# Retuned schedule tables of the hybrid DiT step: loads, weight preparation, conditioning dots, head post-processing, attention jobs and MLP placement

A Trainium2 kernel in Tile, reviewed for correctness before it was run.

## The reference

~~~python
import jax, jax.numpy as jnp
from jax import lax
import numpy as np
D_MODEL = 2048
BATCH = 1
SEQ = 128
DEPTH = 1
DEC_BATCH = 1
DEC_SEQ = 128
PAST_LEN = 128
GRID_W = 64
HEAD_DIM = 128
A_HEADS = 8
A_KV_HEADS = 2
A_GROUP = A_HEADS // A_KV_HEADS
A_WINDOW = 128
BLOCK = 128
B_HEADS = 8
NA_ROWS_MAX = 8
NA_COLS = 16
D_FF = 4 * D_MODEL
ROPE_THETA = 10000.0
EPS = 1e-6
NEG = -1e30
Q_BLOCK = 128
A_Q = A_HEADS * HEAD_DIM
A_KV = A_KV_HEADS * HEAD_DIM
B_QKV = B_HEADS * HEAD_DIM
SPLIT_POINTS = (A_Q, A_Q + A_KV, A_Q + 2 * A_KV, A_Q + 2 * A_KV + B_QKV,
                A_Q + 2 * A_KV + 2 * B_QKV, A_Q + 2 * A_KV + 3 * B_QKV,
                A_Q + 2 * A_KV + 3 * B_QKV + D_MODEL)
IN_WIDTH = A_Q + 2 * A_KV + 3 * B_QKV + 2 * D_MODEL
SCALE = HEAD_DIM ** -0.5
kernel_name = "hybrid_dit_window_gqa_natten_prefix_step"
def rms_norm(x, w):
    xf = x.astype(jnp.float32)
    y = xf * lax.rsqrt(jnp.mean(xf * xf, axis=-1, keepdims=True) + EPS)
    return (y * w.astype(jnp.float32)).astype(x.dtype)
def ada_mod(cvec, w_ada, b_ada):
    m = jax.nn.silu(cvec) @ w_ada + b_ada
    return jnp.split(m, 6, axis=-1)
def softmax_sink(logits, sink_col):
    if sink_col is None:
        return jax.nn.softmax(logits, axis=-1)
    full = jnp.concatenate([logits, jnp.broadcast_to(sink_col, logits.shape[:-1] + (1,)).astype(jnp.float32)], axis=-1)
    return jax.nn.softmax(full, axis=-1)[..., :-1]
def axial_rope(x, T):
    n_freq = HEAD_DIM // 4
    pos = jnp.arange(T)
    row = (pos // GRID_W).astype(jnp.float32)
    col = (pos % GRID_W).astype(jnp.float32)
    inv = ROPE_THETA ** (-jnp.arange(n_freq, dtype=jnp.float32) / n_freq)
    shape = (T,) + (1,) * (x.ndim - 3) + (n_freq,)
    xf = x.astype(jnp.float32)
    xr, xc = jnp.split(xf, 2, axis=-1)
    def rot(xh, ang):
        cos = jnp.cos(ang).reshape(shape)
        sin = jnp.sin(ang).reshape(shape)
        x1, x2 = jnp.split(xh, 2, axis=-1)
        return jnp.concatenate([x1 * cos - x2 * sin, x1 * sin + x2 * cos], axis=-1)
    out = jnp.concatenate([rot(xr, row[:, None] * inv), rot(xc, col[:, None] * inv)], axis=-1)
    return out.astype(x.dtype)
def project_heads(h, w_in, q_norm_a, k_norm_a, q_norm_b, k_norm_b):
    B, T, _ = h.shape
    p = h @ w_in
    qa, ka, va, qb, kb, vb, ga, gb = jnp.split(p, SPLIT_POINTS, axis=-1)
    qa = rms_norm(qa.reshape(B, T, A_KV_HEADS, A_GROUP, HEAD_DIM), q_norm_a)
    ka = rms_norm(ka.reshape(B, T, A_KV_HEADS, HEAD_DIM), k_norm_a)
    va = va.reshape(B, T, A_KV_HEADS, HEAD_DIM)
    qb = rms_norm(qb.reshape(B, T, B_HEADS, HEAD_DIM), q_norm_b)
    kb = rms_norm(kb.reshape(B, T, B_HEADS, HEAD_DIM), k_norm_b)
    vb = vb.reshape(B, T, B_HEADS, HEAD_DIM)
    return qa, ka, va, qb, kb, vb, ga, gb
def merge_branches(oa, ob, ga, gb, w_br_a, w_br_b, w_out):
    B, T = oa.shape[:2]
    ya = oa.reshape(B, T, A_Q) @ w_br_a
    yb = ob.reshape(B, T, B_QKV) @ w_br_b
    return (jax.nn.sigmoid(ga) * ya + jax.nn.sigmoid(gb) * yb) @ w_out
def sq_relu_mlp(h, w_up, w_down):
    return jnp.square(jax.nn.relu(h @ w_up)) @ w_down
def context_attention(q, k, v, sink):
    B, S, Hk, G, D = q.shape
    nb = S // Q_BLOCK
    qb = jnp.moveaxis(q.reshape(B, nb, Q_BLOCK, Hk, G, D), 1, 0)
    sink_col = None if sink is None else sink[None, :, :, None, None]
    def one_block(qblk):
        lg = jnp.einsum("bqhgd,bkhd->bhgqk", qblk, k).astype(jnp.float32) * SCALE
        pr = softmax_sink(lg, sink_col)
        return jnp.einsum("bhgqk,bkhd->bqhgd", pr.astype(v.dtype), v)
    out = lax.map(one_block, qb)
    return jnp.moveaxis(out, 0, 1).reshape(B, S, Hk, G, D)
def latent_window_attention(q, k, v, kc, vc, sink):
    B, T, Hk, G, D = q.shape
    nb = T // BLOCK
    qb = q.reshape(B, nb, BLOCK, Hk, G, D)
    def band(t):
        tp = jnp.pad(t, ((0, 0), (BLOCK, BLOCK), (0, 0), (0, 0)))
        tb = tp.reshape(B, nb + 2, BLOCK, Hk, D)
        return jnp.concatenate([tb[:, :-2], tb[:, 1:-1], tb[:, 2:]], axis=2)
    kband, vband = band(k), band(v)
    qpos = jnp.arange(nb)[:, None] * BLOCK + jnp.arange(BLOCK)[None, :]
    kpos = (jnp.arange(nb)[:, None] - 1) * BLOCK + jnp.arange(3 * BLOCK)[None, :]
    valid = ((kpos[:, None, :] >= 0) & (kpos[:, None, :] < T)
             & (jnp.abs(qpos[:, :, None] - kpos[:, None, :]) <= A_WINDOW))
    lg_loc = jnp.einsum("bnqhgd,bnkhd->bnhgqk", qb, kband).astype(jnp.float32) * SCALE
    lg_loc = jnp.where(valid[None, :, None, None], lg_loc, NEG)
    lg_ctx = jnp.einsum("bnqhgd,bchd->bnhgqc", qb, kc).astype(jnp.float32) * SCALE
    pr = softmax_sink(jnp.concatenate([lg_loc, lg_ctx], axis=-1), sink[None, None, :, :, None, None])
    p_loc = pr[..., :3 * BLOCK].astype(v.dtype)
    p_ctx = pr[..., 3 * BLOCK:].astype(v.dtype)
    out = (jnp.einsum("bnhgqk,bnkhd->bnqhgd", p_loc, vband)
           + jnp.einsum("bnhgqc,bchd->bnqhgd", p_ctx, vc))
    return out.reshape(B, T, Hk, G, D)
def latent_neighbourhood_attention(q, k, v, kc, vc, rpb):
    B, T, H, D = q.shape
    rows = T // GRID_W
    kr = min(NA_ROWS_MAX, rows)
    r = jnp.arange(rows)
    col = jnp.arange(GRID_W)
    rstart = jnp.clip(r - kr // 2, 0, rows - kr)
    row_idx = rstart[:, None] + jnp.arange(kr)[None, :]
    cstart = jnp.clip(col - NA_COLS // 2, 0, GRID_W - NA_COLS)
    K = kr * GRID_W
    qg = q.reshape(B, rows, GRID_W, H, D)
    kg = k.reshape(B, rows, GRID_W, H, D)[:, row_idx].reshape(B, rows, K, H, D)
    vg = v.reshape(B, rows, GRID_W, H, D)[:, row_idx].reshape(B, rows, K, H, D)
    key_row = jnp.broadcast_to(row_idx[:, :, None], (rows, kr, GRID_W)).reshape(rows, K)
    key_col = jnp.tile(col, kr)
    valid = (key_col[None, :] >= cstart[:, None]) & (key_col[None, :] < cstart[:, None] + NA_COLS)
    dr = key_row[:, None, :] - r[:, None, None] + NA_ROWS_MAX - 1
    dc = jnp.clip(key_col[None, :] - col[:, None] + NA_COLS - 1, 0, 2 * NA_COLS - 2)
    bias = rpb[:, dr, dc].astype(jnp.float32)
    lg_loc = jnp.einsum("brwhd,brkhd->bhrwk", qg, kg).astype(jnp.float32) * SCALE + bias[None]
    lg_loc = jnp.where(valid[None, None, None], lg_loc, NEG)
    lg_ctx = jnp.einsum("brwhd,bchd->bhrwc", qg, kc).astype(jnp.float32) * SCALE
    pr = jax.nn.softmax(jnp.concatenate([lg_loc, lg_ctx], axis=-1), axis=-1)
    p_loc = pr[..., :K].astype(v.dtype)
    p_ctx = pr[..., K:].astype(v.dtype)
    out = (jnp.einsum("bhrwk,brkhd->brwhd", p_loc, vg)
           + jnp.einsum("bhrwc,bchd->brwhd", p_ctx, vc))
    return out.reshape(B, T, H, D)
def setup_inputs(seed: int = 0) -> dict:
    key = jax.random.key(seed)
    ks = jax.random.split(key, 24)
    f32 = jnp.float32
    def nrm(k, shape, scale):
        return jax.random.normal(k, shape, f32) * scale
    return {
        "x_prompt": nrm(ks[0], (BATCH, SEQ, D_MODEL), 1.0),
        "x_sample": nrm(ks[1], (DEC_BATCH, DEC_SEQ, D_MODEL), 1.0),
        "cache_a_k": nrm(ks[2], (DEC_BATCH, DEPTH, PAST_LEN, A_KV_HEADS, HEAD_DIM), 1.0),
        "cache_a_v": nrm(ks[3], (DEC_BATCH, DEPTH, PAST_LEN, A_KV_HEADS, HEAD_DIM), 1.0),
        "cache_b_k": nrm(ks[4], (DEC_BATCH, DEPTH, PAST_LEN, B_HEADS, HEAD_DIM), 1.0),
        "cache_b_v": nrm(ks[5], (DEC_BATCH, DEPTH, PAST_LEN, B_HEADS, HEAD_DIM), 1.0),
        "c": nrm(ks[6], (DEC_BATCH, D_MODEL), 1.0),
        "c_ctx": nrm(ks[7], (D_MODEL,), 1.0),
        "norm1_w": 1.0 + nrm(ks[8], (DEPTH, D_MODEL), 0.01),
        "norm2_w": 1.0 + nrm(ks[9], (DEPTH, D_MODEL), 0.01),
        "w_ada": nrm(ks[10], (DEPTH, D_MODEL, 6 * D_MODEL), D_MODEL ** -0.5),
        "b_ada": nrm(ks[11], (DEPTH, 6 * D_MODEL), 0.01),
        "w_in": nrm(ks[12], (DEPTH, D_MODEL, IN_WIDTH), D_MODEL ** -0.5),
        "q_norm_a": 1.0 + nrm(ks[13], (DEPTH, HEAD_DIM), 0.01),
        "k_norm_a": 1.0 + nrm(ks[14], (DEPTH, HEAD_DIM), 0.01),
        "q_norm_b": 1.0 + nrm(ks[15], (DEPTH, HEAD_DIM), 0.01),
        "k_norm_b": 1.0 + nrm(ks[16], (DEPTH, HEAD_DIM), 0.01),
        "sink_a": nrm(ks[17], (DEPTH, A_HEADS), 0.5),
        "rpb_b": nrm(ks[18], (DEPTH, B_HEADS, 2 * NA_ROWS_MAX - 1, 2 * NA_COLS - 1), 0.1),
        "w_br_a": nrm(ks[19], (DEPTH, A_Q, D_MODEL), A_Q ** -0.5),
        "w_br_b": nrm(ks[20], (DEPTH, B_QKV, D_MODEL), B_QKV ** -0.5),
        "w_out": nrm(ks[21], (DEPTH, D_MODEL, D_MODEL), D_MODEL ** -0.5),
        "w_up": nrm(ks[22], (DEPTH, D_MODEL, D_FF), D_MODEL ** -0.5),
        "w_down": nrm(ks[23], (DEPTH, D_FF, D_MODEL), D_FF ** -0.5),
    }
def reference(x_prompt, x_sample, cache_a_k, cache_a_v, cache_b_k, cache_b_v, c, c_ctx,
              norm1_w, norm2_w, w_ada, b_ada, w_in, q_norm_a, k_norm_a, q_norm_b, k_norm_b,
              sink_a, rpb_b, w_br_a, w_br_b, w_out, w_up, w_down):
    xp = x_prompt
    new_ak, new_av, new_bk, new_bv = [], [], [], []
    for l in range(DEPTH):
        sh1, sc1, g1, sh2, sc2, g2 = ada_mod(c_ctx[None, None, :], w_ada[l], b_ada[l])
        h = rms_norm(xp, norm1_w[l]) * (1 + sc1) + sh1
        qa, ka, va, qb, kb, vb, ga, gb = project_heads(h, w_in[l], q_norm_a[l], k_norm_a[l],
                                                        q_norm_b[l], k_norm_b[l])
        sink = sink_a[l].reshape(A_KV_HEADS, A_GROUP)
        oa = context_attention(qa, ka, va, sink)
        ob = context_attention(qb[:, :, :, None, :], kb, vb, None)
        xp = xp + g1 * merge_branches(oa, ob, ga, gb, w_br_a[l], w_br_b[l], w_out[l])
        h2 = rms_norm(xp, norm2_w[l]) * (1 + sc2) + sh2
        xp = xp + g2 * sq_relu_mlp(h2, w_up[l], w_down[l])
        new_ak.append(ka)
        new_av.append(va)
        new_bk.append(kb)
        new_bv.append(vb)
    y_prompt = xp
    new_a_k = jnp.stack(new_ak, axis=1)
    new_a_v = jnp.stack(new_av, axis=1)
    new_b_k = jnp.stack(new_bk, axis=1)
    new_b_v = jnp.stack(new_bv, axis=1)
    xs = x_sample
    T = xs.shape[1]
    for l in range(DEPTH):
        sh1, sc1, g1, sh2, sc2, g2 = ada_mod(c[:, None, :], w_ada[l], b_ada[l])
        h = rms_norm(xs, norm1_w[l]) * (1 + sc1) + sh1
        qa, ka, va, qb, kb, vb, ga, gb = project_heads(h, w_in[l], q_norm_a[l], k_norm_a[l],
                                                        q_norm_b[l], k_norm_b[l])
        qa = axial_rope(qa, T)
        ka = axial_rope(ka, T)
        sink = sink_a[l].reshape(A_KV_HEADS, A_GROUP)
        oa = latent_window_attention(qa, ka, va, cache_a_k[:, l], cache_a_v[:, l], sink)
        ob = latent_neighbourhood_attention(qb, kb, vb, cache_b_k[:, l], cache_b_v[:, l], rpb_b[l])
        xs = xs + g1 * merge_branches(oa, ob, ga, gb, w_br_a[l], w_br_b[l], w_out[l])
        h2 = rms_norm(xs, norm2_w[l]) * (1 + sc2) + sh2
        xs = xs + g2 * sq_relu_mlp(h2, w_up[l], w_down[l])
    y_sample = xs
    return (y_prompt, y_sample, new_a_k, new_a_v, new_b_k, new_b_v)
_drawn_inputs = setup_inputs
def setup_inputs(seed=0):
    import zlib
    import numpy as np
    out = dict(_drawn_inputs(seed))
    spreads = {}
    factors = {'cache_a_k': 2.736,
     'norm1_w': 6.395,
     'norm2_w': 32.191,
     'b_ada': 3.235,
     'q_norm_a': 8.0,
     'k_norm_a': 5.731,
     'q_norm_b': 8.0,
     'k_norm_b': 5.521,
     'sink_a': 8.0,
     'rpb_b': 8.0,
     'cache_a_v': 8.0,
     'cache_b_k': 8.0,
     'cache_b_v': 8.0}
    for name, (base, spread) in spreads.items():
        noise = np.random.default_rng([zlib.crc32(name.encode()), seed]).standard_normal(out[name].shape)
        drawn = base * np.exp(spread * noise) if base else spread * noise
        out[name] = __import__('jax').numpy.asarray(drawn.astype(out[name].dtype))
    for name, factor in factors.items():
        out[name] = (out[name] * factor).astype(out[name].dtype)
    return out
~~~

## The kernel before

This version passed the check below.

Parts that the change does not touch are left out, as marked.

~~~python
from contextlib import ExitStack
import numpy as np
import concourse.bass as bass
import concourse.tile as tile
from concourse import mybir
from concourse._compat import with_exitstack
from concourse.masks import make_identity
F32 = mybir.dt.float32
F32R = mybir.dt.float32r
BF16 = mybir.dt.bfloat16
U16 = mybir.dt.uint16
AF = mybir.ActivationFunctionType
OP = mybir.AluOpType
AX = mybir.AxisListType
P = 128
D = 2048
KC = D // P
HD = 128
NH = 8
GRID_W = 64
NA_COLS = 16
DFF = 8192
EPS = 1e-6
NEG = -1e30
SCALE = HD ** -0.5
PIECES = [[2 * i, 2 * i + 1] for i in range(8)]
GEN = 54
LOAD = 4
FB_DVE = 0
FB1 = 12
H_AT = 41
DOTS1 = [17, 18, 19, 20, 23, 27, 30, 32, 34, 34, 37, 37, 37, 38, 40, 40]
CHUNKS = [2, 2, 2, 4, 6]
NFAST = 8
FAST = {1: (0, 1, 2, 3, 4, 5, 6, 7), 2: (0, 1, 2, 3, 4, 5, 6, 7), 3: (0, 1, 2, 3, 4, 5, 6, 7), 4: (0, 1, 2, 3, 4, 5, 6, 7), 5: (0, 1, 2, 3, 4, 5, 6, 7), 6: (0, 1, 2, 3, 4, 5, 6, 7), 7: (0, 1, 2, 3, 4, 5, 6, 7)}
SUM_BACK = 8
AWAY = [('gB', 0), ('gB', 3), ('gA', 1), ('gB', 1)]
GATE_BACK = 6
SEED_IN = {3: -1, 4: 0}
SEED_N = (1, 2, 3)
HIA = "400113522030440010420200211110041100202342333511313676025142910360060641102322362041732050474443682205452062200032820224629062315003111414070500976030200410286111101410103521135315988144422268052013234215110312255442160307562054430203330210545004238042167505321522284902561121152165643251531160042415120233311010195947134000150023303050471204603303006301576353710211000102412202064225021157350095662144463328110022460421202415391110501235501003758335040521"
JOIN_LO = 0
SEED_AT = 3
LATE = [1, 0, 0]
ROW_AT = [6, 6, 6, 4]
DIRECT = (3,)
LO_DMA = [65, 78, 82, 89, 90, 97, 99, 103, 105, 109, 113, 118, 122, 125, 141, 146, 150, 170, 182, 184, 189, 193, 194, 196, 202, 215, 216, 220, 222, 224, 226, 228, 230, 232, 238, 247, 248, 269, 272, 294, 298, 300, 303, 309, 328, 338, 352, 354, 376, 390, 392, 398, 399, 406, 407, 420, 431, 436, 445, 447, 451]
LO_AHEAD = 2
LOOK = "201030020035025405142323030245135354011214137362491212041535093423042754859620300402041012313236531311421203443144061246112128187513017476163632564999259773731801465750013661168848661827834090919546344371337434033545002662210234540407562242135206142954500200001023915249624706601633350385477610001204138781468387721002171042202401112872117811005006092419040302377977597925546584031245938350522520100172045570726245100025524210143089095350024456001691233623"
RUN = "328227518050231121144111709387020728060092362401441523322508028890024905240221262081468056967314124032144123317353846253680271553300344376618737766031351795278993407793148800759894946056577304835177333290979741846228908972957849188464299610895723874271786923016218151989093198696454849962798795657040649968987568790079369692475230790287495994088976030037138588303766904811996927796839679381766599808978599311762855830218718487347417467973408283570633407067"
CONST_AT = [48, 54, 79, 82, 103, 89]
ADA_AT = [None, 5, 13, 21, 24, 38]
XS_AT = {1: 4, 2: 2, 3: 24}
POST = {('kvA', 0): [62, 66, 75], ('qA', 0): [52, 57, 65], ('qA', 1): [68, 72, 77], ('kB', 0): [68, 77, 82], ('qB', 0): [76, 79, 92], ('kB', 1): [81, 100, 103], ('qB', 1): [80, 95, 100]}
JOBS = [[82, 85, 88, 94, 104], [85, 85, 86, 95, 114], [79, 89, 94, 105, 113], [88, 97, 105, 106, 112], [105, 105, 108, 111, 126], [105, 105, 107, 111, 125], [106, 107, 119, 125, 126], [114, 114, 118, 121, 125]]
SS_AT = [74, 74, 128, 139]
T_AT = [3, 4]
PREP_IN = [5, 7]
DOTS = [45, 45, 46, 49, 51, 52, 54, 58, 59, 60, 60, 61, 63, 64, 66, 70, 71, 72, 73, 76, 76, 78, 79, 80, 80, 83, 83, 85, 86, 87, 88, 91, 95, 96, 96, 97, 99, 101, 102, 102, 102, 102, 105, 107, 108, 108, 109, 109, 111, 112, 114, 115, 119, 120, 121, 121, 123, 123, 126, 126, 133, 133, 133, 134, 134, 136, 137, 137, 139, 140, 141, 142, 146, 147, 148, 149, 156, 157, 158, 158, 159, 159, 172, 174, 174, 175, 175, 175, 180, 181, 181, 185, 185, 185, 186, 186]
DOTS2 = [233, 236, 238, 240, 269, 273, 295, 305, 329, 331, 336, 365, 370, 393, 394, 396, 423, 426, 427, 429, 432, 435, 435, 436, 439, 440, 441, 442, 443, 444, 444, 445]
STAT_AT = [3, 0, -1, 8]
U_AT = [[[3, 3, 4, 6, 8, 19, 21, 22, 24], [14, 14, 15, 15, 16, 20, 22, 30, 30]], [[2, 2, 7, 11, 16, 18, 20, 29, 30], [6, 13, 13, 13, 14, 25, 26, 30, 30]], [[8, 9, 10, 10, 10, 15, 25, 30, 30], [12, 20, 20, 20, 21, 28, 33, 33, 33]], [[7, 7, 7, 8, 9, 10, 11, 11, 15], [4, 4, 5, 5, 6, 8, 19, 26, 31]], [[-1, 5, 7, 9, 11, 17, 21, 29, 30], [2, 2, 2, 2, 3, 23, 31, 31, 32]], [[-1, 4, 6, 8, 12, 26, 28, 29, 29], [8, 9, 9, 11, 11, 20, 26, 32, 32]], [[0, 3, 9, 9, 9, 11, 11, 11, 12], [0, 0, 5, 9, 9, 13, 13, 14, 16]]]
XLO_IN = True
STAY = [(3, 1), (3, 2), (5, 2), (5, 3)]
TL_DMA = [2, 3]
M_TE = (3,)
M_AT = [4, 6, 8]
FLIP = 2
P_UP = [3, 1]
T_UP = [7, 17]
COL = {"qA": 0, "kvA": 1024, "qB": 1536, "kB": 2560, "vB": 3584, "gA": 4608, "gB": 6656}
@with_exitstack
def tile_hybrid_step(ctx: ExitStack, tc: tile.TileContext, a):
    nc = tc.nc
    ctx.enter_context(tc.manual_schedule())
    cp = ctx.enter_context(tc.tile_pool(name="consts", bufs=1))
    gp = ctx.enter_context(tc.tile_pool(name="gen", bufs=GEN))
    sp = ctx.enter_context(tc.tile_pool(name="small", bufs=6))
    pacc = ctx.enter_context(tc.tile_pool(name="pacc", bufs=4, space=bass.MemoryType.PSUM))
    paux = ctx.enter_context(tc.tile_pool(name="paux", bufs=4, space=bass.MemoryType.PSUM))
    dp = ctx.enter_context(tc.tile_pool(name="dram", bufs=1, space=bass.MemoryType.DRAM))
    act, dve, pe, pool, sync = nc.scalar, nc.vector, nc.tensor, nc.gpsimd, nc.sync
    def G(name, dt=F32):
        return gp.tile([P, 1024], dt, name=name, tag="g")
    def SM(n, name):
        return sp.tile([P, 8], F32, name=name, tag="s", bufs=14)[:, :n]
    def bank(name, pool_=None):
        return (pool_ or paux).tile([P, 512], F32, name=name, tag="b")
    def copy(out, in_):
        act.activation(out, in_, AF.Copy)
    def split(hi, lo, full):
        copy(hi, full)
        dve.tensor_tensor(lo, full, hi.bitcast(F32), op=OP.subtract)
    cols = cp.tile([P, 164], F32, name="cols")
    act.dma_start(cols, a["cols"])
    early = [G("early0"), G("early1")]
    crow = early[1][0:2 * KC, 512:768].rearrange("p (a f) -> p a f", a=2)
    act.dma_start(crow[:, 0, :], a["crow"].rearrange("s (k f) -> (s k) f", f=P))
    silu = dp.tile([2 * KC, P], F32, name="silu")
    xnT = [G(f"xnT{g}").rearrange("p (k s t) -> p k s t", k=4, s=2) for g in range(4)]
    for g in range(4):
        sync.dma_start(xnT[g].rearrange("p k s t -> p (k s t)"), a["xT"][g])
    baT = cols[:, 32:128].rearrange("p (a k) -> p a k", k=KC)
    nwT = cols[:, 128:160].rearrange("p (a k) -> p a k", k=KC)
    qkw = cols[:, 160:164]
    wm = G("wm", BF16)[:, 0:512]
    dve.memset(wm, 0.0)
    ps_warm = bank("ps_warm", pacc)
    def warm(n):
        for _ in range(n):
            pe.matmul(ps_warm, wm[:, 0:P], wm, start=True, stop=True)
    onef = early[0][:, 896:1024]
    dve.memset(onef, 1.0)
    pw = cp.tile([P, 16], F32, name="pw")
    pool.memset(pw, -0.5)
    cpad = early[1][:, 0:512].rearrange("p (k m) -> p k m", m=32)
    pool.memset(cpad, 0.0)
    ident = cp.tile([P, P], F32, name="ident")
    make_identity(nc, ident)
    two = cp.tile([P, 2], F32, name="inv")
    inv, epsc = two[:, 0:1], two[:, 1:2]
    pool.memset(inv, 1.0 / (32 * D))
    pool.memset(epsc, HD * EPS)
    first = SM(1, "first")
    act.activation(first, pw[:, 0:1], AF.Sigmoid)
    def rsqrt(out, in_):
        pool.tensor_tensor(out, in_, pw[:, :in_.shape[-1]], op=OP.pow)
    warm(9)
    ps_ss = bank("ps_ss")
    def square_x(g):
        sq = G("sq")
        full = xnT[g].rearrange("p k s t -> p (k s t)")
        act.activation(sq[:, 0:512], full[:, 0:512], AF.Square)
        dve.tensor_tensor(sq[:, 512:1024], full[:, 512:1024], full[:, 512:1024], op=OP.mult)
        for k in range(4):
            pe.matmul(ps_ss[32 * k:32 * k + 32, 0:256], onef[:, 0:32], sq[:, 256 * k:256 * k + 256],
                      start=g == 0, stop=g == 3, tile_position=(0, 32 * k))
    square_x(0)
    sg = early[1][:, 768:800]
    act.activation(sg, cols[:, 0:32], AF.Sigmoid)
    dve.tensor_tensor(cpad[:, :, 0:2].rearrange("p k s -> p s k"),
                      cols[:, 0:32].rearrange("p (s k) -> p s k", s=2),
                      sg.rearrange("p (s k) -> p s k", s=2), op=OP.mult)
    for g in range(1, 4):
        warm(2)
        square_x(g)
    act.activation(crow[:, 1, :], crow[:, 0, :], AF.Sigmoid)
    pool.tensor_tensor(crow[:, 1, :], crow[:, 0, :], crow[:, 1, :], op=OP.mult)
    pool.dma_start(silu, crow[:, 1, :])
    r = SM(2, "r")
    rt = early[0][:, 0:512]
    rD, rB = rt[:, 0:256].rearrange("p (s t) -> p s t", s=2), rt[:, 256:512]
    def stat_tok():
        ss = G("ss")[:, 0:256]
        copy(ss, ps_ss[:, 0:256])
        for s in range(2):
            pe.matmul(ps_ss[:, 256 + s:257 + s], ss[:, s * P:s * P + P], inv, start=True, stop=True)
        dve.tensor_scalar(r, ps_ss[:, 256:258], EPS, None, op0=OP.add)
        pool.tensor_tensor(r, r, pw[:, 0:2], op=OP.pow)
        for s in range(2):
            dve.tensor_scalar(rD[:, s, :], ident, r[:, s:s + 1], None, op0=OP.mult)
    def stat_all():
        ps_r = bank("ps_r")[:, 0:256]
        pe.matmul(ps_r, onef, rD.rearrange("p s t -> p (s t)"), start=True, stop=True)
        copy(rB, ps_r)
    def x_scale(g, k0=0, k1=4):
        v = xnT[g][:, k0:k1].rearrange("p k s t -> p k (s t)")
        dve.tensor_tensor(v, v, rB.unsqueeze(1).to_broadcast([P, k1 - k0, 256]), op=OP.mult)
    def wsrc(w, k0, c0):
        return w[k0 // 2, c0 // 512]
    wsteps = []
    cal = {}
    def at(i, fn):
        cal.setdefault(i, []).append(fn)
    pre = {}
    loads = []
    def load_at(i, fn):
        loads.append((i, len(loads), fn))
    def add_step(src, mm, key, half=0):
        st = {"half": half, "mm": mm, "key": key, "i": len(wsteps), "src": src}
        wsteps.append(st)
        def load():
            if st.pop("load", None):
                st["raw"] = G("raw")
                sync.dma_start(st["raw"], src)
        st["load"] = load
        load_at(st["i"] - LOAD, load)
    def add_w(w, k0, c0, mm, key):
        for half in range(2):
            add_step(wsrc(w, k0 + 2 * half, c0), mm, key, half)
    def prep_hi(st):
        st["hi"] = G("wH", F32R)
        copy(st["hi"], st["raw"])
    def prep_lo(st, k):
        if k == 0:
            st["lo"] = G("wL", F32R)
        c = slice(512 * k, 512 * k + 512)
        dve.tensor_tensor(st["lo"][:, c], st["raw"][:, c], st["hi"].bitcast(F32)[:, c], op=OP.subtract)
    def prep_a(st):
        if "load" in st:
            st["load"]()
        if "prep" in st:
            if "prep_a" in st:
                st.pop("prep_a")()
        elif "hi" not in st:
            prep_hi(st)
    def prep_b(st):
        if "prep" in st:
            st.pop("prep")()
            return
        if "lo" not in st:
            st["lo"] = G("wL", F32R)
            dve.tensor_tensor(st["lo"], st["raw"], st["hi"].bitcast(F32), op=OP.subtract)
        st.pop("raw")
        st["hl"] = tuple(st.pop(n).rearrange("p (k n) -> p k n", k=2) for n in ("hi", "lo"))
    def minus_plus(lo, hi, src):
        act.activation(lo, hi.bitcast(F32), AF.Copy, scale=-1.0)
        pool.dma_start(lo, src.bitcast(F32R), accum_op=OP.add)
    def lo_dma(st):
        if "lo_dma" in st:
            st.pop("lo_dma")(st)
            return
        if "hi" not in st:
            prep_hi(st)
        st["lo"] = G("wL", F32R)
        minus_plus(st["lo"], st["hi"], st["src"])
    prep_next = [0, 0]
    def prep_to(end, hi_ahead=1):
        for q, (ahead, fn) in enumerate(((hi_ahead, prep_a), (0, prep_b))):
            while prep_next[q] < min(len(wsteps), end + ahead):
                fn(wsteps[prep_next[q]])
                prep_next[q] += 1
    by_dma = sorted(LO_DMA)
    def run():
        loads.sort(key=lambda x: x[:2])
        for st in wsteps:
            while loads and loads[0][0] <= st["i"] + int(RUN[st["i"]]):
                loads.pop(0)[2]()
            for j in sorted(j for j in pre if j <= st["i"]):
                for fn in pre.pop(j):
                    fn()
            to = st["i"] + int(LOOK[st["i"]]) + 1
            while by_dma and by_dma[0] < to + LO_AHEAD:
                prep_to(by_dma[0] - LO_AHEAD)
                if "load" in wsteps[by_dma[0]]:
                    wsteps[by_dma[0]]["load"]()
                lo_dma(wsteps[by_dma.pop(0)])
            prep_to(to, int(HIA[st["i"]]))
            st["mm"](st)
            st["hl"] = None
            st["mm"] = None
            for fn in cal.pop(st["i"], []):
                fn()
    def mm3(acc, stat, st, first, last, seeded=False):
        wh, wl = st["hl"]
        for k in range(2):
            kk = 2 * st["half"] + k
            for tb in range(2):
                sh, sl = stat(kk, tb)
                f, l = first and k == 0 and not seeded, last and k == 1
                kw = {"skip_group_check": True} if seeded else {}
                pe.matmul(acc[tb], sh, wh[:, k, :], start=f, stop=False, **kw)
                pe.matmul(acc[tb], sh, wl[:, k, :], start=False, stop=False, **kw)
                pe.matmul(acc[tb], sl, wh[:, k, :], start=False, stop=l, **kw)
    def pair_load(box, nsub, fb):
        for q in range(4):
            box[fb, q] = G("araw")
            sync.dma_start(box[fb, q], a["w_pair"][nsub, fb][:, 1024 * q:1024 * q + 1024])
    def pair_mm_q(box, j, fb, q, alone=False):
        if j == 0 and q == 0:
# ... lines 271 to 298 left out
    for n in range(2):
        mod[n] = (cp.tile([P, KC, 2], F32, name=f"shT{n}"), cp.tile([P, KC, 2], F32, name=f"scT{n}"))
    hH, hL = [None] * 4, [None] * 4
    def make_h(k0, nk):
        shT, scT = mod[0]
# ... lines 304 to 318 left out
    w_in = a["w_in"]
    first_units = [("qA", 0), ("qA", 1), ("kvA", 0), ("qB", 0), ("qB", 1), ("kB", 0), ("kB", 1), ("vB", 0), ("vB", 1)]
    late_units = []
    nf = len(first_units)
# ... lines 323 to 328 left out
    def seed(box, src):
        box["acc"] = [bank("acc", pacc) for _ in range(2)]
        for tb in range(2):
            copy(box["acc"][tb], src[:, tb, :])
    def start_steps(u, k0, nk, held, hold, seed_step=None):
        box = {}
        seeded = seed_step is not None
        def mm(st, kt):
            if kt == 0 and not seeded:
# ... lines 338 to 368 left out
    def mod_pair(f):
        box, k0 = {}, 2 * f
        i = ADA_AT[f]
        for j in range(2):
            load_at(i, lambda j=j: pair_load(box, 0, k0 + j))
# ... lines 374 to 378 left out
    for f in range(1, FB1 // 2):
        mod_pair(f)
    for g, i in XS_AT.items():
        at(i, lambda g=g: x_scale(g))
    k0 = 0
    order, ends = list(first_units), len(CHUNKS) - 1
    for c, nk in enumerate(CHUNKS):
# ... lines 386 to 389 left out
        for j, u in enumerate(order):
            seed_step = len(wsteps) - nk // 2 + SEED_IN[c] if c in SEED_IN and j >= 2 else None
            start_steps(u, k0, nk, c > 0 and j < 2, c < ends and j >= nf - 2, seed_step)
        order = order[-2:] + order[:-2]
        k0 += nk
    def begin():
        sts, mb, accs = wsteps[:3], ({}, {}), {}
        halves = [slice(512 * k, 512 * k + 512) for k in range(2)]
        for k in range(2):
            pair_load(mb[k], 0, k)
            for st in sts:
                if k == 0:
                    st.pop("load")
                    st["raw"], st["mm"], st["prep"] = G("raw"), lambda st: None, lambda: None
                sync.dma_start(st["raw"][:, halves[k]], st["src"][:, halves[k]])
        loads.sort(key=lambda x: x[:2])
# ... lines 406 to 465 left out
    begin()
    def unit(w, c0, ktiles, stat, evac, key, seed_from=None, late=0):
        box = {}
        n = len(ktiles)
# ... lines 470 to 493 left out
    def unit_gate(u):
        def evac(acc):
# ... lines 496 to 498 left out
            if u in AWAY:
                gate_mem[u] = dp.tile([P, 1024], F32, name=f"gm_{u[0]}{u[1]}")
# ... lines 501 to 512 left out
    def load_consts():
# ... lines 514 to 518 left out
        sk = cp.tile([P, 2, NH], F32, name="sink")
        sync.dma_start(sk[:, 0, :], a["sink_a"][0].partition_broadcast(P))
        K2["rc"], K2["w3"], K2["sk"] = rc, wb, sk
    def make_consts():
        rc, wb, sk = (K2.pop(n) for n in ("rc", "w3", "sk"))
        dve.tensor_scalar(wb, wb, float(HD) ** 0.5, None, op0=OP.mult)
        dve.tensor_scalar(qkw, qkw, float(HD) ** 0.5, None, op0=OP.mult)
        K2["wb"] = {"kvA": wb[:, 1, :], "kB": wb[:, 2, :]}
        for n, name in enumerate(("qA", "kvA")):
            t = rt[:, 256 * n:256 * n + 256].rearrange("p (a b c) -> p a b c", a=2, b=4)
            w4 = wb[:, n, :].rearrange("p (b c) -> p b c", c=32)
# ... lines 530 to 532 left out
            K2["rope", name] = t
        dve.tensor_scalar(sk[:, 1, :], sk[:, 0, :], -1.0, None, op0=OP.mult)
        K2["sink"], K2["nsink"] = sk[:, 0, :], sk[:, 1, :]
    def load_caches():
# ... lines 537 to 559 left out
    s0 = len([st for st in wsteps if st["key"] in first_units])
    load_at(CONST_AT[0], load_consts)
    at(CONST_AT[1], make_consts)
    load_at(CONST_AT[2], load_caches)
    load_at(CONST_AT[3], load_bias)
    for r in range(2):
        at(CONST_AT[4 + r], lambda r=r: mask_bias(r))
    T = {}
    qk = {}
# ... lines 569 to 579 left out
    def qk_apply(u, nh):
# ... lines 581 to 583 left out
        for s in range(2):
            for h in range(nh):
                act.activation(x4[:, s, h, :], x4[:, s, h, :], AF.Copy, scale=r[:, s * nh + h:s * nh + h + 1])
        if name in ("kvA", "kB"):
            dve.tensor_tensor(x4[:, 0], x4[:, 0], K2["wb"][name].unsqueeze(1).to_broadcast([P, nh, HD]), op=OP.mult)
        if name in ("qA", "kvA"):
            rc = K2["rope", name]
            y = x4[:, 1].rearrange("p h (b c) -> p h b c", c=32)
# ... lines 592 to 597 left out
            dve.tensor_tensor(x4[:, 1], x4[:, 1], sq[:, 0], op=OP.add)
        if name == "kvA":
            pool.dma_start(a["new_a_k"][0, 0].rearrange("t h d -> t (h d)"), raw[:, 0, 0:256])
            pool.dma_start(a["new_a_v"][0, 0].rearrange("t h d -> t (h d)"), raw[:, 0, 256:512])
        if name == "kB":
            pool.dma_start(a["new_b_k"][0, 0, :, 4 * u[1]:4 * u[1] + 4, :].rearrange("t h d -> t (h d)"), raw[:, 0, :])
    def qk_T(u, nh):
        x4 = units[u].rearrange("p s (h d) -> p s h d", d=HD)
        t = G(f"T_{u[0]}{u[1]}").rearrange("p (s h d) -> p s h d", s=2, d=HD)
        for s in range(2):
            ps = bank("ps_qT")
            for h in range(nh):
                pe.transpose(ps[:, h * P:(h + 1) * P], x4[:, s, h, :], ident)
            w = {"qA": (0, None), "qB": (2, 2), "kB": (None, 3)}.get(u[0], (None, None))[s]
            dst = t[:, s, 0:nh, :].rearrange("p h d -> p (h d)")
            if w is None:
                copy(dst, ps[:, 0:nh * P])
            else:
# ... lines 616 to 619 left out
    def qk_planes(u, nh):
        pl = gp.tile([P, 2048], U16, name=f"pl{u[0]}{u[1]}", tag="g")[:, 0:512 * nh]
# ... lines 622 to 627 left out
    def qk_flip(u, nh):
        pl = qk[u]
        qk[u] = gp.tile([P, 2048], U16, name=f"pT{u[0]}{u[1]}", tag="g")[:, 0:512 * nh]
        sync.dma_start_transpose(qk[u].rearrange("p (j t) -> p j t", t=P), pl)
    def qk_join(u, nh):
        T[u] = G(f"T_{u[0]}{u[1]}")[:, 0:256 * nh].rearrange("p (s h d) -> p s h d", s=2, d=HD)
        full = T[u].rearrange("p s h d -> p (s h d)")
        copy(full.bitcast(U16).rearrange("p (c e) -> p e c", e=2), qk.pop(u).rearrange("p (e c) -> p e c", e=2))
        for s, w in enumerate({"qB": (2, 2), "kB": (None, 3)}.get(u[0], ())):
            if w is not None:
                v = T[u][:, s].rearrange("p h d -> p (h d)")
                act.activation(v, v, AF.Copy, scale=qkw[:, w:w + 1])
    for u, ps in POST.items():
        nh = 2 if u[0] == "kvA" else 4
        assert ps[0] >= end_of(u)
        fs = (qk_stat, qk_apply, qk_planes, qk_flip, qk_join) if len(ps) > 3 else (qk_stat, qk_apply, qk_T)
# ... lines 644 to 648 left out
    def att_job(mix, s, g, flips):
# ... lines 650 to 652 left out
        def kT(h, b):
            if mix == "A":
                return T["kvA", 0][:, s, g, :] if b == 0 else K2["kTcA"][:, g, :]
            return T["kB", g][:, s, h, :] if b == 0 else K2["kTcB"][:, 4 * g + h, :]
        def v(h, b):
            if mix == "A":
                return units["kvA", 0][:, s, 256 + g * P:256 + (g + 1) * P] if b == 0 else K2["ca"][:, 1, g, :]
            return units["vB", g][:, s, h * P:(h + 1) * P] if b == 0 else K2["cbv"][:, 4 * g + h, :]
        def scores():
# ... lines 662 to 670 left out
        def softmax():
# ... lines 672 to 675 left out
            if mix == "B" and s == 1:
# ... lines 677 to 681 left out
                dve.tensor_reduce(mx, prob[:, :, 0:nk], axis=AX.X, op=OP.max)
                dve.tensor_scalar(nm, mx, -1.0, None, op0=OP.mult)
                for h in range(4):
                    act.activation(prob[:, h, 0:nk], prob[:, h, 0:nk], AF.Exp, bias=nm[:, h:h + 1], accum_out=den[:, h:h + 1])
            else:
# ... lines 687 to 690 left out
                else:
                    dve.tensor_scalar(nm, mx, -SCALE, None, op0=OP.mult)
                for h in range(4):
                    act.activation(prob[:, h, 0:nk], sv[h // hb][:, h % hb, :], AF.Exp, bias=nm[:, h:h + 1], scale=SCALE,
# ... lines 695 to 715 left out
        def probs_planes():
            st["pl"] = gp.tile([P, 2048], U16, name="plP", tag="g")[:, 0:1024 * nb]
# ... lines 718 to 722 left out
        def probs_flip():
            st["pT"] = gp.tile([P, 2048], U16, name="pTP", tag="g")[:, 0:1024 * nb]
# ... lines 725 to 746 left out
    att_end = 0
    for (mix, s, g), js in zip([("A", 0, 0), ("A", 1, 0), ("A", 0, 1), ("A", 1, 1), ("B", 0, 0), ("B", 1, 0), ("B", 0, 1), ("B", 1, 1)], JOBS):
        need = [POST["kvA", 0][-1] + 1, POST["qA", g][-1] + 1] if mix == "A" else [
            POST["kB", g][-1] + 1, POST["qB", g][-1] + 1, end_of(("vB", g)) + 1]
        assert js[0] >= max(need) and list(js) == sorted(js)
        for i, f in zip(js, att_job(mix, s, g, len(js) > 5), strict=True):
# ... lines 753 to 763 left out
    at(sig_at, sigmoids)
    mH, mL = [None] * 4, [None] * 4
    aH, aL = {}, {}
    up_r = {}
# ... lines 768 to 777 left out
    def halves(key, name):
        return gp.tile([P, 2048], U16, name=f"{name}{key[0]}{key[1]}", tag="g")
# ... lines 780 to 827 left out
    def br_unit(n):
# ... lines 829 to 853 left out
        else:
            e = end_of(("yb", n))
            at(e + M_AT[0], lambda: part(("m", n), mt.pop(n)))
            at(e + M_AT[1], lambda: flip(("m", n)))
            at(e + M_AT[2], trans_end)
            at(e + M_AT[2] + JOIN_LO, trans_lo)
    br0 = len(wsteps)
    for n in range(4):
# ... lines 862 to 873 left out
    ssq2 = cp.tile([P, 2, 4], F32, name="ssq2")
# ... lines 875 to 930 left out
    def norm2(s):
# ... lines 932 to 936 left out
        for n in range(4):
# ... lines 938 to 941 left out
            else:
                dve.tensor_scalar(h2f[n][:, s, :], x1[n][:, s, :], r, None, op0=OP.mult)
    def norm2_T(s, g):
        shT, scT = mod[1]
# ... lines 946 to 961 left out
    def norm2_at(p, s):
        T, S = (lambda g: lambda: norm2_T(s, g)), (lambda g: lambda: norm2_split(s, g))
# ... lines 964 to 978 left out
    def x1_away(n):
        x1d[n] = dp.tile([P, 1024], F32, name=f"x1d{n}")
# ... lines 981 to 985 left out
    def up_unit(n):
# ... lines 987 to 989 left out
        else:
            unit(w, c0, [0, 4, 8, 12], h2_stat,
                 lambda acc: [up_evac(n, acc[s], s) for s in range(2)], ("up", n))
        at(end_of(("up", n)) + P_UP[n], lambda: up_planes(n))
        at(end_of(("up", n)) + P_UP[n] + FLIP, lambda: up_flip(n))
        at(end_of(("up", n)) + T_UP[n], lambda: up_T(n))
        at(end_of(("up", n)) + T_UP[n] + JOIN_LO, lambda: up_T_lo(n))
    def last_unit(w, c0, ktiles, stat, evac_s, key, seed_from=None):
        box = {"hl": {}}
        n = 2 * len(ktiles)
# ... lines 1000 to 1049 left out
    def up_pair(p):
# ... lines 1051 to 1077 left out
        for pos, is_fast in enumerate(kinds):
# ... lines 1079 to 1106 left out
            def y_sums(b=b, x_lo=x_lo):
                X, Y = b["X"], b["y"].pop("raw")
# ... lines 1109 to 1130 left out
            def mm_y(st, b=b, j=j, pos=pos, end=end):
                u0, u1 = (G(f"up{n}").rearrange("p (s n) -> p s n", s=2) for n in (n0, n1)) if end else (None, None)
                if end:
                    copy(u0[:, 0, :], box["Q1"])
# ... lines 1135 to 1177 left out
    def down_unit(p, n):
# ... lines 1179 to 1181 left out
        def evac(acc):
# ... lines 1183 to 1192 left out
            if n in SEED_N and p < last - 1 and (p, n) not in STAY:
                sum_mem[p, n] = dp.tile([P, 1024], F32, name=f"sm{p}{n}")
# ... lines 1195 to 1199 left out
        if p == last and n == 3:
            last_unit(a["w_down"], 512 * n, [4 * j for j in PIECES[p]], stat, lambda acc, s, *c: out_s(acc, n, s, *c), ("down", p, n),
                      (lambda: dsum.pop(n)) if seeded else None)
            return
        unit(a["w_down"], 512 * n, [4 * j for j in PIECES[p]], stat, evac, ("down", p, n),
             (lambda: dsum.pop(n)) if seeded else None, late=LATE[0] if n < 3 and p < last else 0)
    for n in PIECES[0]:
        up_unit(n)
    for n in range(4):
        at(end_of(("up", 0)) + 1 + n, lambda n=n: x1_away(n))
    for g in range((nfast + 1) // 2):
        at(max(end_of(("up", 0)) + STAT_AT[g], end_of(("up", 1)) + 1) if g == 3 else end_of(("up", 0)) + STAT_AT[g],
           lambda g=g: fast_stat(g))
    for p in range(len(PIECES)):
# ... lines 1214 to 1216 left out
        elif p < last:
            up_pair(p + 1)
            for n, places in zip(PIECES[p + 1], U_AT[p]):
                fs = (lambda n=n: up_act(n, AF.Relu), lambda n=n: up_act(n, AF.Square), lambda n=n: up_planes(n, (0,)),
                      lambda n=n: up_planes(n, (1,)), lambda n=n: up_flip(n), lambda n=n: join_half(("a", n), 0),
# ... lines 1222 to 1229 left out
    gcol = {"g1": cp.tile([P, 2, KC], F32, name="gc_g1")}
    g2col = [cp.tile([P, 2, 4], F32, name=f"gc_g2{n}") for n in range(4)]
# ... lines 1232 to 1242 left out
    def dot(box, job, second, s, tag):
# ... lines 1244 to 1251 left out
        out = sp.tile([P, 1024], mybir.dt.uint8, name="junk", tag="J", bufs=2)
# ... lines 1253 to 1259 left out
    def gate_rows(which):
# ... lines 1261 to 1264 left out
        grow[which] = dp.tile([2 * KC, P], F32, name=f"gr_{which}")
# ... lines 1266 to 1271 left out
    def gate_row2(n):
# ... lines 1273 to 1276 left out
        grow["g2", n] = dp.tile([8, P], F32, name=f"gr_g2{n}")
# ... lines 1278 to 1283 left out
    def dots2():
        for j, h, tag in ((0, 0, "b"), (8, 1, "b"), (16, 0, "c"), (20, 1, "c")):
            load_at(DOTS2[j] - 5, lambda h=h, tag=tag: load_cond(h, (tag, h)))
        jobs = [(fb, h, "b") for h in range(2) for fb in range(8)]
        jobs += [(4 * n + f, h, "c") for n in (2, 3) for h in range(2) for f in range(4)]
        for i, (fb, h, tag) in zip(DOTS2, jobs, strict=True):
            box = {}
            load_at(i - 2, lambda box=box, fb=fb, h=h: dot_load(box, ("g2", fb), h))
            for s in range(2):
                ex(i + s, lambda box=box, fb=fb, h=h, s=s, tag=tag: dot(box, ("g2", fb), h, s, (tag, h)))
        for n in range(4):
            i = DOTS2[(15, 15, 23, 31)[n]] + ROW_AT[n]
            while wsteps[i]["key"][0] != "down":
                i += 1
# ... lines 1298 to 1318 left out
    jobs1 = [((0, w), fb) for fb in range(FB1, KC) for w in range(2)]
    first = list(zip(DOTS1, [(j, 0, 0) for j in jobs1] + [(j, 1, 1) for j in jobs1], strict=True))
    placed = list(zip(DOTS, [(j, 1, 0) for j in g1 + ss] + [(j, 0, 1) for j in g1 + ss], strict=True))
    assert DOTS[-1] < end_of(("out", 2))
    dots(first + placed, "a")
    if first:
# ... lines 1325 to 1349 left out
_INS = ["x_prompt", "x_sample", "cache_a_k", "cache_a_v", "cache_b_k", "cache_b_v", "c", "c_ctx", "norm1_w", "norm2_w",
        "w_ada", "b_ada", "w_in", "q_norm_a", "k_norm_a", "q_norm_b", "k_norm_b", "sink_a", "rpb_b", "w_br_a", "w_br_b",
        "w_out", "w_up", "w_down"]
_OUTS = [("y_prompt", (1, 128, 2048)), ("y_sample", (1, 128, 2048)), ("new_a_k", (1, 1, 128, 2, 128)),
         ("new_a_v", (1, 1, 128, 2, 128)), ("new_b_k", (1, 1, 128, 8, 128)), ("new_b_v", (1, 1, 128, 8, 128))]
def _rope_table():
# ... lines 1356 to 1359 left out
    for i, p in enumerate((pos // GRID_W, pos % GRID_W)):
        ang = p.astype(np.float32)[:, None] * inv
        out[:, 0, 2 * i] = out[:, 0, 2 * i + 1] = np.cos(ang)
        out[:, 1, 2 * i], out[:, 1, 2 * i + 1] = -np.sin(ang), np.sin(ang)
    return out.reshape(128, 2 * HD)
def _layout(x):
# ... lines 1366 to 1393 left out
    out["cache_b_kT"] = x["cache_b_k"][0, 0].transpose(2, 1, 0)
    q, k = np.arange(P)[:, None], np.arange(P)[None, :]
    rpb = x["rpb_b"][0]
    dr = k // GRID_W - q // GRID_W + rpb.shape[1] // 2
# ... lines 1398 to 1400 left out
def kernel(**inputs):
# ... lines 1402 to 1407 left out
    for n, v in given.items():
        arrays[f"in_{n}"] = v
        aps[n] = nc.dram_tensor(f"in_{n}", v.shape, mybir.dt.from_np(v.dtype), kind="ExternalInput").ap()
    for n, shape in _OUTS:
        aps[n] = nc.dram_tensor(f"out_{n}", shape, F32, kind="ExternalOutput").ap()
# ... lines 1413 to 1417 left out
~~~

## The change

The change replaces the hand-placed schedule tables with a new set of positions, so that loads, hi/lo weight splits, conditioning dots and attention stages fall into better gaps between matmul steps. All seven `POST` entries become five-stage, and the four sample-side `JOBS` become seven-stage. This moves the q/k and probability transposes off TensorE and PSUM onto 16-bit planes that are flipped by DMA transpose and rejoined. Fewer weight low parts come from the accumulating DMA, and the row and up-projection placements are shifted to match. No function body is edited.

~~~diff
--- before.py
+++ after.py
@@ -28,47 +28,47 @@
 LOAD = 4
 FB_DVE = 0
 FB1 = 12
 H_AT = 41
-DOTS1 = [17, 18, 19, 20, 23, 27, 30, 32, 34, 34, 37, 37, 37, 38, 40, 40]
+DOTS1 = [10, 11, 18, 20, 21, 22, 23, 24, 29, 31, 32, 33, 34, 36, 38, 40]
 CHUNKS = [2, 2, 2, 4, 6]
 NFAST = 8
 FAST = {1: (0, 1, 2, 3, 4, 5, 6, 7), 2: (0, 1, 2, 3, 4, 5, 6, 7), 3: (0, 1, 2, 3, 4, 5, 6, 7), 4: (0, 1, 2, 3, 4, 5, 6, 7), 5: (0, 1, 2, 3, 4, 5, 6, 7), 6: (0, 1, 2, 3, 4, 5, 6, 7), 7: (0, 1, 2, 3, 4, 5, 6, 7)}
 SUM_BACK = 8
 AWAY = [('gB', 0), ('gB', 3), ('gA', 1), ('gB', 1)]
 GATE_BACK = 6
 SEED_IN = {3: -1, 4: 0}
 SEED_N = (1, 2, 3)
-HIA = "400113522030440010420200211110041100202342333511313676025142910360060641102322362041732050474443682205452062200032820224629062315003111414070500976030200410286111101410103521135315988144422268052013234215110312255442160307562054430203330210545004238042167505321522284902561121152165643251531160042415120233311010195947134000150023303050471204603303006301576353710211000102412202064225021157350095662144463328110022460421202415391110501235501003758335040521"
+HIA = "130120432411124020745302132013071142231550398540290513282012411100026230220639704515800313041560201185155000151930520621402215122653300139270399038258030704262797520961310010316234503930751590769593285063242144181422552112162812204160404874215217890021553234002730225562084524507152542036801134338929137216613453046001431110523602663710241013276900256560634040543361410333073644751124201576502543477927302048573220539001055004974570541631035221001098077318"
 JOIN_LO = 0
 SEED_AT = 3
 LATE = [1, 0, 0]
-ROW_AT = [6, 6, 6, 4]
+ROW_AT = [21, 13, 5, 4]
 DIRECT = (3,)
-LO_DMA = [65, 78, 82, 89, 90, 97, 99, 103, 105, 109, 113, 118, 122, 125, 141, 146, 150, 170, 182, 184, 189, 193, 194, 196, 202, 215, 216, 220, 222, 224, 226, 228, 230, 232, 238, 247, 248, 269, 272, 294, 298, 300, 303, 309, 328, 338, 352, 354, 376, 390, 392, 398, 399, 406, 407, 420, 431, 436, 445, 447, 451]
+LO_DMA = [53, 67, 71, 76, 91, 111, 125, 133, 135, 146, 149, 151, 170, 175, 179, 181, 185, 187, 193, 197, 200, 203, 215, 220, 222, 226, 228, 230, 239, 273, 294, 305, 311, 316, 339, 354, 362, 392, 406, 408, 412, 427, 437, 446, 447, 451]
 LO_AHEAD = 2
-LOOK = "201030020035025405142323030245135354011214137362491212041535093423042754859620300402041012313236531311421203443144061246112128187513017476163632564999259773731801465750013661168848661827834090919546344371337434033545002662210234540407562242135206142954500200001023915249624706601633350385477610001204138781468387721002171042202401112872117811005006092419040302377977597925546584031245938350522520100172045570726245100025524210143089095350024456001691233623"
-RUN = "328227518050231121144111709387020728060092362401441523322508028890024905240221262081468056967314124032144123317353846253680271553300344376618737766031351795278993407793148800759894946056577304835177333290979741846228908972957849188464299610895723874271786923016218151989093198696454849962798795657040649968987568790079369692475230790287495994088976030037138588303766904811996927796839679381766599808978599311762855830218718487347417467973408283570633407067"
-CONST_AT = [48, 54, 79, 82, 103, 89]
-ADA_AT = [None, 5, 13, 21, 24, 38]
-XS_AT = {1: 4, 2: 2, 3: 24}
-POST = {('kvA', 0): [62, 66, 75], ('qA', 0): [52, 57, 65], ('qA', 1): [68, 72, 77], ('kB', 0): [68, 77, 82], ('qB', 0): [76, 79, 92], ('kB', 1): [81, 100, 103], ('qB', 1): [80, 95, 100]}
-JOBS = [[82, 85, 88, 94, 104], [85, 85, 86, 95, 114], [79, 89, 94, 105, 113], [88, 97, 105, 106, 112], [105, 105, 108, 111, 126], [105, 105, 107, 111, 125], [106, 107, 119, 125, 126], [114, 114, 118, 121, 125]]
+LOOK = "736302020205002115142222200143404304203004044040619394926358217918103348154151072602155444541105064132510033024136029544164840440625604263117604925164932217902639387335602330186908800422158841685126200003636722304255405063404060500224766270485882005973245070425014542157922383210646348580273440430080153834335364151270044206563231330498138284310039068918623314045669698403831312136055306033222346023060146132441347411510720022421172226244130246340697865104"
+RUN = "949745906800471153436401760888342492029314221896093510285456192841972055058442560846700310376340412221160514544350759738447470506088796289292028456430159430354299279990409513761993068336927990232311668203971347158609317620213051777279689145789438965681196163620275222984166122891001478954578181766604211864956935903013726791371552120867837188862639790826615036163432662984726645798697027728956796526915625083847080999630778843482319666953595300971251365751"
+CONST_AT = [46, 48, 85, 89, 105, 96]
+ADA_AT = [None, 5, 13, 22, 24, 38]
+XS_AT = {1: 4, 2: 12, 3: 28}
+POST = {('kvA', 0): [67, 73, 75, 77, 77], ('qA', 0): [54, 58, 62, 62, 69], ('qA', 1): [69, 73, 75, 77, 79], ('kB', 0): [63, 74, 77, 83, 87], ('qB', 0): [74, 76, 86, 89, 98], ('kB', 1): [77, 97, 99, 106, 108], ('qB', 1): [78, 80, 97, 101, 102]}
+JOBS = [[80, 92, 94, 102, 107], [84, 84, 87, 89, 94, 104, 108], [86, 87, 91, 94, 123], [88, 100, 102, 106, 107, 109, 115], [101, 103, 111, 123, 126], [104, 105, 106, 108, 108, 109, 124], [112, 117, 120, 124, 127], [110, 113, 119, 119, 122, 123, 128]]
 SS_AT = [74, 74, 128, 139]
 T_AT = [3, 4]
 PREP_IN = [5, 7]
-DOTS = [45, 45, 46, 49, 51, 52, 54, 58, 59, 60, 60, 61, 63, 64, 66, 70, 71, 72, 73, 76, 76, 78, 79, 80, 80, 83, 83, 85, 86, 87, 88, 91, 95, 96, 96, 97, 99, 101, 102, 102, 102, 102, 105, 107, 108, 108, 109, 109, 111, 112, 114, 115, 119, 120, 121, 121, 123, 123, 126, 126, 133, 133, 133, 134, 134, 136, 137, 137, 139, 140, 141, 142, 146, 147, 148, 149, 156, 157, 158, 158, 159, 159, 172, 174, 174, 175, 175, 175, 180, 181, 181, 185, 185, 185, 186, 186]
-DOTS2 = [233, 236, 238, 240, 269, 273, 295, 305, 329, 331, 336, 365, 370, 393, 394, 396, 423, 426, 427, 429, 432, 435, 435, 436, 439, 440, 441, 442, 443, 444, 444, 445]
-STAT_AT = [3, 0, -1, 8]
-U_AT = [[[3, 3, 4, 6, 8, 19, 21, 22, 24], [14, 14, 15, 15, 16, 20, 22, 30, 30]], [[2, 2, 7, 11, 16, 18, 20, 29, 30], [6, 13, 13, 13, 14, 25, 26, 30, 30]], [[8, 9, 10, 10, 10, 15, 25, 30, 30], [12, 20, 20, 20, 21, 28, 33, 33, 33]], [[7, 7, 7, 8, 9, 10, 11, 11, 15], [4, 4, 5, 5, 6, 8, 19, 26, 31]], [[-1, 5, 7, 9, 11, 17, 21, 29, 30], [2, 2, 2, 2, 3, 23, 31, 31, 32]], [[-1, 4, 6, 8, 12, 26, 28, 29, 29], [8, 9, 9, 11, 11, 20, 26, 32, 32]], [[0, 3, 9, 9, 9, 11, 11, 11, 12], [0, 0, 5, 9, 9, 13, 13, 14, 16]]]
+DOTS = [35, 41, 45, 46, 47, 50, 50, 51, 51, 57, 58, 61, 63, 64, 65, 67, 69, 70, 71, 73, 75, 76, 76, 77, 78, 79, 81, 84, 85, 86, 87, 92, 92, 94, 96, 99, 100, 100, 101, 102, 104, 105, 105, 107, 107, 108, 111, 111, 113, 114, 115, 116, 119, 120, 121, 124, 124, 124, 126, 127, 129, 129, 133, 134, 134, 135, 136, 136, 139, 144, 146, 146, 147, 152, 154, 158, 158, 159, 160, 163, 169, 169, 170, 171, 171, 176, 176, 176, 176, 176, 178, 181, 186, 187, 189, 190]
+DOTS2 = [232, 233, 265, 265, 271, 295, 300, 301, 331, 331, 335, 361, 364, 388, 398, 400, 424, 425, 426, 428, 430, 432, 434, 434, 434, 435, 439, 440, 442, 443, 443, 445]
+STAT_AT = [3, 0, -1, 15]
+U_AT = [[[0, 1, 3, 4, 8, 15, 17, 20, 21], [2, 8, 13, 16, 17, 19, 23, 26, 31]], [[1, 4, 14, 16, 18, 18, 25, 29, 30], [9, 10, 12, 12, 14, 20, 21, 27, 27]], [[8, 8, 9, 10, 12, 20, 21, 23, 24], [4, 9, 15, 16, 18, 22, 22, 30, 32]], [[2, 7, 7, 8, 9, 10, 12, 12, 12], [3, 3, 3, 8, 8, 10, 18, 29, 32]], [[6, 6, 11, 11, 11, 13, 18, 26, 28], [0, 3, 5, 5, 8, 14, 22, 26, 28]], [[0, 2, 2, 8, 14, 21, 23, 24, 28], [5, 6, 9, 9, 9, 21, 25, 29, 31]], [[2, 7, 9, 9, 9, 10, 11, 11, 12], [-1, -1, 9, 9, 10, 10, 11, 13, 14]]]
 XLO_IN = True
 STAY = [(3, 1), (3, 2), (5, 2), (5, 3)]
 TL_DMA = [2, 3]
 M_TE = (3,)
-M_AT = [4, 6, 8]
+M_AT = [1, 3, 9]
 FLIP = 2
-P_UP = [3, 1]
-T_UP = [7, 17]
+P_UP = [2, 1]
+T_UP = [5, 11]
 COL = {"qA": 0, "kvA": 1024, "qB": 1536, "kB": 2560, "vB": 3584, "gA": 4608, "gB": 6656}
 @with_exitstack
 def tile_hybrid_step(ctx: ExitStack, tc: tile.TileContext, a):
     nc = tc.nc
~~~

## The check

The check is the build for the chip, then a run in the instruction-level simulator with its race detector on. The run must end, and the outputs must be finite and agree with the reference within bounds. The ways it can end:

A. it passes
B. a data race: two accesses to the same memory (SBUF, PSUM or DRAM) that nothing orders, a PSUM bank conflict among them
C. a semaphore race: a wait that different increments can meet, or an increment or clear that is not ordered with a wait and can change what the wait sees
D. deadlock or hang: instructions wait on each other for ever, whether the build finds the cycle, the simulator stops, or the run times out
E. NaN or inf turns up in an output or on the way
F. wrong values: finite, but they differ from the reference by more than the check allows
G. a read of memory that was never written or still holds another tile's data, or an access out of bounds
H. the build refuses the kernel: no space, an operand or instruction that the hardware rules do not allow, or a check of the builder such as low-precision accumulation
I. the chip stops the program with an error

## The review, before the run

Only tables change, but two of them also select code by the length of their entries. `fs = (qk_stat, qk_apply, qk_planes, qk_flip, qk_join) if len(ps) > 3 else (qk_stat, qk_apply, qk_T)` picks the path by list length. Every `POST` entry had three numbers and now has five, so `qk_T` is no longer called and `qk_join` runs for all seven units. `len(js) > 5` likewise turns on `flips` for jobs 1, 3, 5 and 7.

**The two q/k paths compared (least trusted place).** Each unit needs its norm weight once per stream, where s=0 is the prompt and s=1 the sample.
- kvA: s=0 is multiplied by `K2["wb"]` in `qk_apply`, and s=1 gets the weight inside the rope table. Neither path adds anything, so it is safe.
- kB: s=0 uses `K2["wb"]`. For s=1 both paths use column 3, so it is safe.
- qB: both paths use `(2, 2)`, so it is safe.
- qA, s=1: the weight is in the rope table, so it is safe.
- qA, s=0: `qk_T` has `"qA": (0, None)`, which scales by `qkw[:, 0:1]`. `qk_join` has only `{"qB": (2, 2), "kB": (None, 3)}.get(u[0], ())`, so for qA the loop is empty.

Nothing visible makes up for the missing scale.
- `qk_apply` weights s=0 only for `("kvA", "kB")`, and `K2["wb"]` has no qA entry.
- `qkw` is laid out per head dimension on partitions, so the token-major `qk_planes` could not use it.
- `qk_flip` is shown whole and only transposes.
- A correction hidden in the omitted score lines would have to depend on the path, because the old version already applied the weight in `qk_T`.

Size of the effect: `qkw` also carries `float(HD) ** 0.5`, about 11.3, and `q_norm_a` is about 8. Prompt A queries would come out about 90 times too small. True logits have a standard deviation near 8 × 5.7 = 46; these would be near 0.5. A sharp softmax becomes nearly uniform, weighed against sinks of spread 4. `y_prompt` is then finite and far off. `new_a_k` and `new_a_v` stay right, because they come from kvA.

**Order and asserts.**
- JOBS starts: A/g0 needs max(77, 69)+1 = 78 and has 80 and 84. A/g1 needs 80 and has 86 and 88. B/g0 needs 99 and has 101 and 104. B/g1 needs 109 and has 112 and 110. All lists are sorted.
- `make_consts` at 48 reuses `rt`, which holds `rB`. The last `x_scale` is now at 28, so `rB` has been read by then. The first `qk_apply` is at 58.
- `x_scale(3)` at 28 precedes `H_AT` = 41. `DOTS1` still ends at 40.
- `DOTS[-1]` = 190 must be below `end_of(("out", 2))`. By step counting that is about 191, which is tight but holds.

**Planes and shapes.**
- `pl` is 512·nh u16: 2048 for nh=4 and 1024 for kvA. The joined tile is 256·nh fp32, which matches.
- Probability planes are 1024·nb, which is 2048 for nb=2 and fits.
- Copying u16 through fp32 is exact below 2^24.

**DMA transposes.** The Trainium skill's DMA page warns that two transposing streams in flight corrupt each other. The visible flip is on `sync`, and Tile serializes streams, so this is closed.

**PSUM.** Removing `ps_qT` eases `paux`, and no accumulation group changes its start flags.

**Slots.** The flipped q/k path holds `pl`, `pT` and `T` tiles in the 54 slots of `gen` for longer. A build-time slot deadlock cannot be excluded without the omitted lines. Fewer `LO_DMA` entries and freed PSUM work the other way.

**String tables.** Each table needs one digit per step. The new strings look the same length as the old ones.

Chances: A 15, B 2, C 1, D 9, E 1, F 67, G 2, H 3, I 0.

Forecast: F

## The result

The version gave wrong values.

~~~text
output 0 (1, 128, 2048): relative error 7.813e-01 (under 2e-2 is asked for); farthest at (0, 14, 237): 8524.3466796875 for -1201.9168701171875
output 1 (1, 128, 2048): relative error 7.648e-06 (under 2e-2 is asked for); farthest at (0, 48, 293): 971.9984130859375 for 971.8668212890625
output 2 (1, 1, 128, 2, 128): relative error 6.007e-07 (under 2e-2 is asked for); farthest at (0, 0, 60, 0, 15): 8.925858497619629 for 8.92584228515625
output 3 (1, 1, 128, 2, 128): relative error 5.851e-07 (under 2e-2 is asked for); farthest at (0, 0, 63, 0, 37): 5.2773613929748535 for 5.277382850646973
output 4 (1, 1, 128, 8, 128): relative error 5.951e-07 (under 2e-2 is asked for); farthest at (0, 0, 76, 7, 41): 21.133943557739258 for 21.133962631225586
output 5 (1, 1, 128, 8, 128): relative error 5.860e-07 (under 2e-2 is asked for); farthest at (0, 0, 13, 7, 80): -25.27033805847168 for -25.270315170288086
~~~

## Why

The fault is a norm weight that one of two alternative paths never applies. `POST` is a table of positions, but its list lengths also choose code: `fs = (qk_stat, qk_apply, qk_planes, qk_flip, qk_join) if len(ps) > 3 else (qk_stat, qk_apply, qk_T)`. Before the change all seven entries had three numbers, so all seven units of the table went through `qk_T`. After it all seven have five, so all seven units go through `qk_join`, which the earlier tables never selected.

The weight tables of the two paths differ in one entry. `qk_T` holds `{"qA": (0, None), "qB": (2, 2), "kB": (None, 3)}`, and `qk_join` holds `{"qB": (2, 2), "kB": (None, 3)}.get(u[0], ())`. For `qA` the second lookup gives an empty tuple, so the loop over streams does nothing. The missing item is the scale of stream 0, the prompt, by `qkw[:, 0:1]`. Stream 1 has `None` in `qk_T` because its weight is already in the rope table.

Nothing else in the printed lines supplies it. `qk_apply` multiplies stream 0 by `K2["wb"]` only for `("kvA", "kB")`, and `K2["wb"]` has no `qA` entry. `qk_flip` only transposes.

The size fits the message. `make_consts` multiplies `qkw` by `float(HD) ** 0.5`, about 11.3, and `q_norm_a` is about 8. The prompt's A queries are therefore about 90 times too small. Logits that should have a standard deviation near 46 have one near 0.5. The softmax is then nearly flat and competes with sinks of spread 4, so the A branch of the prompt is wrong, and so are the residual and the MLP after it.

The pattern of the outputs points to the same place.
- Output 0, `y_prompt`, is off by 7.813e-01.
- Output 1, `y_sample`, agrees to 7.648e-06. The weights and most of the retuned stages serve both streams, so they are sound.
- Outputs 2 to 5 agree to about 6e-07. The prompt's new keys and values are right; queries are not an output.
- The prompt's jobs still have five entries, so `len(js) > 5` gives them the same attention path as before. The seven-stage path is used only by the sample, which is right.

No repair is shown. The smallest one is to restore the entry in `qk_join` (not run):

`for s, w in enumerate({"qA": (0, None), "qB": (2, 2), "kB": (None, 3)}.get(u[0], ())):`

The existing body then scales `T[u][:, 0]` by `qkw[:, 0:1]`, as `qk_T` does. This would cure the arithmetic, because column 0 is the one used by the version that passed. `make_consts` at 48 precedes the joins at 69 and 79, and the A jobs of those groups start at 80 or later. Giving the two `qA` entries three stages again would also restore the scale (not run), but would leave the trap in `qk_join`.

`HIA`, `LOOK`, `RUN`, `LO_DMA`, `DOTS1`, `DOTS`, `DOTS2`, `U_AT` and the other position tables need no part in this explanation. No run isolates the single entry, so a second fault confined to the prompt is not strictly excluded. Nothing in the result calls for one.

## On a chip

Yes, a chip would also give a wrong `y_prompt`, and this fault would raise no error, because the multiplication is simply never issued. This rests on the kernel's code; it is a fault of arithmetic and not an objection of the checker alone.

## The review in hindsight

The review found the fault and chose the right letter. The deciding step was to notice that the new list lengths select `qk_join` in place of `qk_T`, and then to compare the two weight tables unit by unit and stream by stream. That isolated `qA` at s=0. It also closed the obvious escape: a correction in the omitted lines would have to depend on the path, since the old version already applied the weight in `qk_T`. Its prediction that `new_a_k` and `new_a_v` would stay right held.

Two checks were left open. The review could not exclude a slot deadlock from the printed lines. "The new strings look the same length as the old ones" is not a count, and a `LOOK` or `HIA` string shorter than the number of steps would have failed at its lookup, as would a `RUN` string that ends while loads remain, at `int(RUN[st["i"]])`. The kernel was built and the run went to its end, so neither did harm.

## What to carry to other kernels

When a table of positions also selects code by the length of its entries, treat a change of length as a change of code and read the newly selected branch as if it had just been written. Where two paths are meant to be interchangeable, compare them for every unit and every stream, including the default of each dictionary lookup: `.get(key, ())` turns a missing entry into silently skipped work. When one stream's output is wrong and the other's is right, look first at the steps that treat the two streams differently.
